# A change to a kernel

A Trainium2 kernel in Tile for eight cores. Each change is traced through the code before it is run; then its result is given, and at the end why.

## The inputs

From the reference program:

~~~python
D_MODEL = 1024
BATCH = 1
SEQ = 128
DEPTH = 2
DEC_BATCH = 1
DEC_SEQ = 1024
PAST_LEN = 128
GRID_W = 64
EXPAND = 2
D_INNER = EXPAND * D_MODEL
N_MIXERS = 2
N_FGROUPS = 8
FG_DIM = D_INNER // N_FGROUPS
N_LRU_HEADS = 8
LRU_HEAD_DIM = D_INNER // N_LRU_HEADS
LRU_C = 8.0
CONV_W = 4
CONV_LEFT = 2
EPS = 1e-6
POS_BASE = 10000.0
kernel_name = "hybrid_fnet_rglru_diffusion_step"
_drawn_inputs = setup_float32
def setup_float32(seed: int = 0) -> dict:
    key = jax.random.key(0)
    ks = iter(jax.random.split(key, 40))
    nrm = lambda shape, s: jax.random.normal(next(ks), shape, jnp.float32) * s
    D, DI = D_MODEL, D_INNER
    def lam_init():
        u = jax.random.uniform(next(ks), (2, DI), jnp.float32, 0.9, 0.999)
        p = u ** (1.0 / LRU_C)
        return jnp.log(p) - jnp.log1p(-p)
    return {
        "x_prompt": nrm((BATCH, SEQ, D), 1.0),
        "x_sample": nrm((DEC_BATCH, DEC_SEQ, D), 1.0),
        "state_lru_1": nrm((DEC_BATCH, 2, DI), 0.5),
        "c": nrm((DEC_BATCH, D), 1.0),
        "c_ctx": nrm((D,), 1.0),
        "norm_g_0": 1.0 + nrm((D,), 0.02),
        "w_ada_0": nrm((D, 3 * D), 0.5 * D ** -0.5),
        "b_ada_0": nrm((3 * D,), 0.02),
        "w_in_0": nrm((D, 2 * DI), D ** -0.5),
        "w_fmix_0": nrm((N_FGROUPS, FG_DIM, FG_DIM), FG_DIM ** -0.5),
        "b_fmix_0": nrm((DI,), 0.02),
        "w_out_0": nrm((DI, D), DI ** -0.5),
        "norm_g_1": 1.0 + nrm((D,), 0.02),
        "w_ada_1": nrm((D, 3 * D), 0.5 * D ** -0.5),
        "b_ada_1": nrm((3 * D,), 0.02),
        "w_in_1": nrm((D, 2 * DI), D ** -0.5),
        "conv_w_1": nrm((CONV_W, DI), CONV_W ** -0.5),
        "conv_b_1": nrm((DI,), 0.02),
        "w_rgate_1": nrm((2, N_LRU_HEADS, LRU_HEAD_DIM, LRU_HEAD_DIM), LRU_HEAD_DIM ** -0.5),
        "b_rgate_1": nrm((2, DI), 0.02),
        "w_igate_1": nrm((2, N_LRU_HEADS, LRU_HEAD_DIM, LRU_HEAD_DIM), LRU_HEAD_DIM ** -0.5),
        "b_igate_1": nrm((2, DI), 0.02),
        "lam_1": lam_init(),
        "w_out_1": nrm((DI, D), DI ** -0.5),
        "final_g": 1.0 + nrm((D,), 0.02),
    }
def setup_float32(seed=0):
    import zlib
    import numpy as np
    out = dict(_drawn_inputs(seed))
    spreads = {}
    factors = {'state_lru_1': 3.401,
     'norm_g_0': 8.0,
     'b_ada_0': 4.91,
     'b_fmix_0': 8.0,
     'norm_g_1': 3.249,
     'b_rgate_1': 8.0,
     'b_igate_1': 7.177,
     'final_g': 2.837}
    for name, (base, spread) in spreads.items():
        noise = np.random.default_rng([zlib.crc32(name.encode()), seed]).standard_normal(out[name].shape)
        drawn = base * np.exp(spread * noise) if base else spread * noise
        out[name] = __import__('jax').numpy.asarray(drawn.astype(out[name].dtype))
    for name, factor in factors.items():
        out[name] = (out[name] * factor).astype(out[name].dtype)
    return out
def setup_inputs():
    return {k: jnp.asarray(v).astype(jnp.bfloat16) for k, v in setup_float32(0).items()}
~~~

## The kernel

This version passes the check below. Lines that stand in the diff are not repeated here, as marked.

~~~python
import numpy as np
import ml_dtypes
from contextlib import ExitStack
import concourse.bass as bass
import concourse.tile as tile
from concourse import mybir
BF = mybir.dt.bfloat16
F32 = mybir.dt.float32
ACT = mybir.ActivationFunctionType
ALU = mybir.AluOpType
RG = [list(range(8))]
C8 = ("core_a", "core_b", "hbm")
EPS = 1e-6
def input_shard_spec():
    return {
        "x_prompt": (None, C8, None),
        "x_sample": (None, C8, None),
        "state_lru_1": (None, None, C8),
        "w_ada_0": (None, C8),
        "b_ada_0": (C8,),
        "w_ada_1": (None, C8),
        "b_ada_1": (C8,),
        "w_fmix_0": (C8, None, None),
        "b_fmix_0": (C8,),
        "conv_w_1": (None, C8),
        "conv_b_1": (C8,),
        "w_rgate_1": (None, C8, None, None),
        "b_rgate_1": (None, C8),
        "w_igate_1": (None, C8, None, None),
        "b_igate_1": (None, C8),
        "lam_1": (None, C8),
    }
def _tables():
    bf = ml_dtypes.bfloat16
    n, d = 1024, 1024
    q = d // 4
    omega = 1.0 / (10000.0 ** (np.arange(q, dtype=np.float32) / np.float32(q)))
    t = np.arange(n)
    er = (t // 64)[:, None].astype(np.float32) * omega
    ec = (t % 64)[:, None].astype(np.float32) * omega
    pos = np.concatenate([np.sin(er), np.cos(er), np.sin(ec), np.cos(ec)], -1).astype(bf)
    s = np.arange(512)[:, None].astype(np.float64)
    k = np.arange(513)[None, :].astype(np.float64)
    ph = 2 * np.pi * ((s * k) % 1024) / 1024
    cs = np.concatenate([np.cos(ph), np.sin(ph[:, :512])], 1) / 32.0
    c = np.arange(256)[:, None] * np.arange(256)[None, :] % 256
    chan = np.concatenate([np.cos(2 * np.pi * c / 256), np.sin(2 * np.pi * c / 256)], 1) / 16.0
    p = np.arange(128)[:, None] * np.arange(128)[None, :] % 128
    pr = np.concatenate([np.cos(2 * np.pi * p / 128), -np.sin(2 * np.pi * p / 128)], 1) / np.sqrt(128.0)
    alt = np.ones((1, 513))
    alt[0, 1::2] = -1
    alt /= 32.0
    return dict(
        pos=pos, cs=cs.astype(bf), chan=chan.astype(bf), pr=pr.astype(bf), alt=alt.astype(bf),
        idb=np.eye(128).astype(bf), idf=np.eye(128).astype(np.float32),
        ones=np.ones((128, 128)).astype(bf),
    )
def kernel(tc, ins, outs):
    nc = tc.nc
    T = {k: nc.inline_tensor(v, name="tab_" + k) for k, v in _tables().items()}
    dep = mybir.DependencyInfo(mybir.DependencyClass.Sync, mybir.DependencyReason.DATA)
    ET = mybir.EngineType
    with ExitStack() as top:
        sb = top.enter_context(tc.sbuf_pool(name="sb", bufs=1))
        wb = top.enter_context(tc.sbuf_pool(name="wb", bufs=2))
        PP = {}
        pstack = top.enter_context(ExitStack())
        def psum_phase(n, **bufs):
            pstack.close()
# ... lines 70 to 82 stand in the diff
            return cur[0].tile(shape, dt, name=name)
        def W(shape, dt, name, **kw):
            return cur[1].tile(shape, dt, name=name, **kw)
        def off(c):
            return 512 * (c // 3) + 144 * (c % 3)
        BANKS = ((0, 3), (3, 3), (6, 2))
        mall = [S([128, 24, 2], F32, f"mall{i}") for i in range(2)]
        hall = [L([128, 8, 2, 144], BF, f"hall{i}") for i in range(4)]
        y0a = [L([128, 8, 144], BF, f"y0a{t}") for t in range(2)]
        es = top.enter_context(ExitStack())
        cc = es.enter_context(tc.collective(replica_groups=RG, shared_outs=[x[:] for x in (*mall, *hall, *y0a)], sems=8))
        sems = list(cc.sems)
        top.enter_context(tc.manual_schedule(engines={ET.PE, ET.Activation, ET.DVE, ET.SP}))
        def xchg(dst, src, gather):
            sem = sems.pop(0)
            if gather:
                kw = dict(repeat="R p f -> S p R f")
            else:
                kw = dict(rearrange="R p S f -> S p R f")
            inc = cc.remote_dma_broadcast_einops(dst, src, remote_sem=sem, **kw)
            cc.wait_inc(sem, inc, acquire=[dst])
            return cc.last_trigger
        def after(d, t):
            tc.add_manual_dep(d.ins, t.ins.name, dep, reason="order")
            return d
        V_ = nc.vector
        A_ = nc.scalar
        mm = nc.tensor.matmul
        ld = nc.sync.dma_start
        def r128(ap):
            return ap.rearrange("(a p) -> a p", p=128)
        def kp(ap):
            return ap.rearrange("(k p) n -> p k n", p=128)
        prA = S([27, 128], BF, "prA")
        prB = S([47, 128], BF, "prB")
        idb = S([128, 128], BF, "idb")
        xs = L([128, 1024], BF, "xs")
        xp = L([16, 1024], BF, "xp")
        pos = L([128, 1024], BF, "pos")
        wada = [L([128, 8, 384], BF, f"wada{i}") for i in range(2)]
        for r0, ap in ((0, r128(ins["c"][0, :])), (8, r128(ins["c_ctx"][:]))):
            A_.dma_start(prA[r0:r0 + ap.shape[0], :], ap)
        A_.dma_start(idb[:], T["idb"][:, :])
        A_.dma_start(prA[16:19, :], r128(ins["b_ada_0"][:]))
        A_.dma_start(prA[19:27, :], r128(ins["norm_g_0"][:]))
        ld(xs[:], ins["x_sample"][0, :, :])
        ld(xp[:], ins["x_prompt"][0, :, :])
        pid = nc.sync.partition_id()
        ld(pos[:], T["pos"][bass.ds(pid * 128, 128), :])
        ld(wada[0][:], kp(ins["w_ada_0"][:, :]))
        w0 = kp(ins["w_in_0"][:, :])
        wu0 = L([128, 8, 256], BF, "wu0")
        wz0 = L([128, 8, 256], BF, "wz0")
        ld(wu0[:], w0[:, :, bass.ds(pid * 256, 256)])
        wfm = L([128, 2, 256], BF, "wfm")
        ld(wfm[:], kp(ins["w_fmix_0"][0, :, :]))
        chan = L([128, 2, 512], BF, "chan")
        ld(chan[:], kp(T["chan"][:, :]))
        def memset(shape, dt, name, v):
            t = S(shape, dt, name)
            nc.gpsimd.memset(t[:], v)
            return t
        epst = memset([128, 1], F32, "epst", EPS)
        ss = memset([128, 2], F32, "ss", 1024.0)
        ones = memset([128, 128], BF, "ones", 1.0)
        def preload(name):
            tc.keep_in_program_order(A_.preload_act_table_set(name))
        preload("natural_log_exp_and_others")
# ... lines 151 to 172 stand in the diff
                       start=k == 0, stop=k == 7)
            mo = S([128, 3, 2], F32, f"mo{i}")
            V_.tensor_tensor(mo[:], ps[:, 0:6].rearrange("p (t j) -> p t j", j=2),
                             bias.unsqueeze(2).broadcast_to([128, 3, 2]), ALU.add)
            xchg(mall[i][:].rearrange("p (r t) j -> p r (t j)", r=8), mo[:].rearrange("p t j -> p (t j)"), True)
        def gscale(i, g):
# ... lines 179 to 189 stand in the diff
        xn = L([128, 1024], BF, "xn")
        xpn = L([16, 1024], BF, "xpn")
        V_.tensor_scalar(xn[:, 0:512], xpos[:, 0:512], ss[:, 0:1], None, ALU.mult)
# ... lines 193 to 201 stand in the diff
            nc.tensor.transpose(ps[:, o:o + 16], xpn[:, f0:f0 + 128], idb[0:16, 0:16])
        gs0 = gscale(0, pA[:, 19:27])
        sh0 = mall[0][:, 0:8, :]
        for q in range(4):
            for c in (2 * q, 2 * q + 1):
                for j, sl in ((0, slice(16, 144)), (1, slice(0, 16))):
                    src = pts[q][:, 144 * (c % 2):144 * (c % 2) + 144][:, sl]
                    if q % 2:
                        A_.activation(h0[:, c, sl], src, ACT.Identity, bias=sh0[:, c, j:j + 1], scale=gs0[:, c, j:j + 1])
                    else:
                        V_.tensor_scalar(h0[:, c, sl], src, gs0[:, c, j:j + 1], sh0[:, c, j:j + 1], ALU.mult, ALU.add)
# ... lines 213 to 218 stand in the diff
        prt = L([128, 256], BF, "prt")
        ld(prt[:], T["pr"][:, :])
        alt = L([1, 513], BF, "alt")
        ld(alt[:], T["alt"][:, :])
        ld(wada[1][:], kp(ins["w_ada_1"][:, :]))
        for r0, ap in [(0, r128(ins["norm_g_1"][:])), (8, r128(ins["final_g"][:])), (16, r128(ins["b_ada_1"][:])),
                       (19, r128(ins["b_fmix_0"][:])), (29, r128(ins["conv_b_1"][:]))]:
            ld(prB[r0:r0 + ap.shape[0], :], ap)
        for r0, nm in [(21, "conv_w_1"), (31, "b_rgate_1"), (35, "b_igate_1"), (39, "lam_1")]:
            ap = ins[nm][:, :].rearrange("d (t p) -> (d t) p", p=128)
            ld(prB[r0:r0 + ap.shape[0], :], ap)
        ld(prB[43:47, :], ins["state_lru_1"][0, :, :].rearrange("d (t p) -> (d t) p", p=128))
        wo0 = wb.tile([128, 16, 1024], BF, name="w32")
        wo_src = ins["w_out_0"][:, :].rearrange("(ct p) n -> p ct n", p=128)
        for g in range(4):
            ld(wo0[:, 4 * g:4 * g + 4, :], wo_src[:, 4 * g:4 * g + 4, :])
        wr = [[None, None], [None, None]]
        for gi, nm in enumerate(("w_rgate_1", "w_igate_1")):
            for d in range(2):
                w = S([128, 2, 256], BF, f"wg{gi}{d}")
                ld(w[:], kp(ins[nm][d, 0, :, :]))
# ... lines 240 to 270 stand in the diff
                    mm_h(up[t], wu0, t, k, k == 0, k == 7)
        uT = [L([128, 1153], BF, f"uT{t}") for t in range(2)]
        Ue = [L([128, 512], BF, f"Ue{t}") for t in range(2)]
# ... lines 274 to 312 stand in the diff
        pB = transp_rows(prB, 47, "pB")
        ada(1, pB[:, 16:19])
        y0s = [L([128, 8, 144], BF, f"y0s{t}") for t in range(2)]
        trigs = []
        for t in range(2):
# ... lines 318 to 347 stand in the diff
        after(ld(wu1[:, 0:2, :], w1[:, 0:2, 0:2048]), trigs[0])
        for g in (1, 2, 3):
            after(ld(wu1[:, 2 * g:2 * g + 2, :], w1[:, 2 * g:2 * g + 2, 0:2048]), trigs[1])
        def lam_consts():
            lam = pB[:, 39:43]
            e1 = S([128, 4], F32, "e1")
            A_.activation(e1[:], lam, ACT.Abs)
            A_.activation(e1[:], e1[:], ACT.Exp, scale=-1.0)
            A_.activation(e1[:], e1[:], ACT.Ln, bias=1.0)
            sp = S([128, 4], F32, "sp")
            V_.tensor_scalar(sp[:], lam, -1.0, 0.0, ALU.mult, ALU.max)
            V_.tensor_tensor(sp[:], sp[:], e1[:], ALU.add)
            sp4n = S([128, 4], F32, "sp4n")
            sp2 = S([128, 4], F32, "sp2")
            V_.tensor_scalar(sp4n[:], sp[:], -4.0, None, ALU.mult)
            V_.tensor_scalar(sp2[:], sp[:], 2.0, None, ALU.mult)
            bh = S([128, 8], F32, "bh")
            V_.tensor_scalar(bh[:], pB[:, 31:39], 0.5, None, ALU.mult)
            diag = S([128, 8, 128], BF, "diag")
# ... lines 367 to 374 stand in the diff
                for r in range(8):
                    mm(ps[b][:, 144 * (c - c0):144 * (c - c0) + 144], lhsT=wo[:, 2 * r + t, 128 * c:128 * c + 128], rhs=ya[:, r, :],
                       start=t == 0 and r == 0 and c == c0, stop=t == 1 and r == 7 and c == c0 + n - 1)
        def out_evac(ps, gate, xin, xout, b):
            c0, n = BANKS[b]
            for c in range(c0, c0 + n):
# ... lines 381 to 387 stand in the diff
        preload("natural_log_exp_and_others")
        sp4n, sp2, bh, diag = lam_consts()
        gs1 = gscale(1, pB[:, 0:8])
        for b in range(3):
# ... lines 392 to 420 stand in the diff
        es.close()
# ... lines 422 to 435 stand in the diff
            ps = banks()
# ... lines 437 to 478 stand in the diff
                for r in range(c0, c0 + n):
                    for k in range(8):
                        mm(ps[:, off(r):off(r) + 144], lhsT=wz1[:, k, (2 * r + t) * 128:(2 * r + t) * 128 + 128],
                           rhs=h1[:, k, :], start=k == 0 and r == c0, stop=k == 7 and r == c0 + n - 1)
            return ps
        def z_silu(t, ps):
# ... lines 485 to 492 stand in the diff
                for o0, n in ((0, 512), (512, 512), (1024, 128)):
                    mm(ps[:, o0:o0 + n], lhsT=wr[gi][d][:, k, 128 * jt:128 * jt + 128], rhs=uc[k][:, o0:o0 + n],
                       start=k == 0, stop=k == 1)
            return ps
        st = S([128, 4], F32, "st")
        y1s = [L([128, 8, 144], BF, f"y1s{t}") for t in range(2)]
        un = {}
        yd = {}
        def gates(jt, d):
            x = 2 * d + jt
            rp = gate_mm(0, d, jt)
            tr = W([128, 1152], F32, name="tr")
            A_.activation(tr[:], rp[:, 0:1152], ACT.Tanh, bias=bh[:, x:x + 1], scale=0.5)
            ip = gate_mm(1, d, jt)
            ti = W([128, 1152], BF, name="ti")
            A_.activation(ti[:], ip[:, 0:1152], ACT.Tanh, bias=bh[:, 4 + x:5 + x], scale=0.5)
            a = W([128, 1152], F32, name="a")
            A_.activation(a[:], tr[:], ACT.Exp, bias=sp4n[:, x:x + 1], scale=sp4n[:, x:x + 1])
            q = W([128, 1152], BF, name="q")
            A_.activation(q[:], tr[:], ACT.Tanh, bias=sp2[:, x:x + 1], scale=sp2[:, x:x + 1])
            iu = W([128, 1152], BF, name="iu")
            V_.scalar_tensor_tensor(iu[:], ti[:], 1.0, uc[jt][:], ALU.add, ALU.mult)
            V_.scalar_tensor_tensor(iu[:], a[:], 1.0, iu[:], ALU.add, ALU.mult)
            un[jt, d] = (a, q, iu)
        def root(jt, d):
            q = un[jt, d][1]
            A_.activation(q[:], q[:], ACT.Sqrt, scale=0.25)
        def scan(jt, d):
            x = 2 * d + jt
            a, q, iu = un[jt, d]
            V_.tensor_tensor(iu[:], iu[:], q[:], ALU.mult)
            y = W([128, 1152], BF, name=f"y{d}")
            init = pB[:, 43 + x:44 + x]
            def rv(z, s0, e0):
                return z[:, s0:e0][:, ::-1] if d else z[:, s0:e0]
            V_.tensor_tensor_scan(rv(y, 0, 1024), rv(a, 0, 1024), rv(iu, 0, 1024), init, ALU.mult, ALU.add)
            V_.tensor_tensor_scan(rv(y, 1024, 1152), rv(a, 1024, 1152), rv(iu, 1024, 1152), 0.0, ALU.mult, ALU.add)
            e = 1024 if d else 1151
            nc.gpsimd.tensor_copy(st[:, x:x + 1], y[:, e:e + 1])
            yd[jt, d] = y
        def y_out(jt):
            for s0, s1, o0, o1 in ((0, 1024, 16, 144), (1024, 1152, 0, 16)):
                V_.tensor_tensor(y1s[jt][:, :, o0:o1], yd[jt, 0][:, s0:s1].rearrange("p (r s) -> p r s", r=8),
                                 yd[jt, 1][:, s0:s1].rearrange("p (r s) -> p r s", r=8), ALU.add)
            xchg(y1a[jt][:], y1s[jt][:], False)
        yz = []
        def gated(t):
            o = L([128, 8, 144], BF, f"yz{t}")
            V_.tensor_tensor(o[:], y1a[t][:], g1[t][:], ALU.mult)
            yz.append(o)
        gates(0, 0)
        gates(0, 1)
        root(0, 0)
        root(0, 1)
        scan(0, 0)
        scan(0, 1)
        y_out(0)
        gates(1, 0)
        gates(1, 1)
        root(1, 0)
        root(1, 1)
        zp = [z_mm(0), z_mm(1)]
        z_silu(0, zp[0])
        z_silu(1, zp[1])
        preload("natural_log_exp_and_others")
        scan(1, 0)
        gated(0)
        scan(1, 1)
        y_out(1)
        xchg(sta[:], st[:], True)
        psum_phase(3, bk=8)
        po = banks()
        for b in range(3):
            out_mm(wo1, yz[0], po, 0, b)
# ... lines 567 to 575 stand in the diff
            for c in range(c0, c0 + n):
                V_.tensor_scalar(xf[:, c, :], xT[0][:, c, :], pB[:, 8 + c:9 + c], None, ALU.mult)
                nc.tensor.transpose(pn[0][:, 128 * c:128 * c + 128], xf[:, c, 16:144], idb[:])
                nc.tensor.transpose(pn[1][0:16, 128 * c:128 * c + 128], xf[:, c, 0:16], idb[:])
        ps, = banks(1)
        for c in range(8):
            mm(ps[:, 0:1], lhsT=sq[:, c, 16:144], rhs=ones[:, 0:1], start=c == 0, stop=c == 7)
        for c in range(8):
            mm(ps[:, 1:2], lhsT=sq[:, c, 0:128], rhs=ones[:, 0:1], start=c == 0, stop=c == 7)
        rr = S([128, 2], F32, "rr")
        A_.activation(rr[:], ps[:, 0:2], ACT.Ln, bias=epst[:], scale=1.0 / 1024)
        A_.activation(rr[:], rr[:], ACT.Exp, scale=-0.5)
        fs = L([128, 1024], BF, "fs")
        fp_ = L([16, 1024], BF, "fp_")
        V_.tensor_scalar(fs[:, 0:512], pn[0][:, 0:512], rr[:, 0:1], None, ALU.mult)
        xchg(fins[0][:], fs[:, 0:512], True)
        A_.activation(fp_[:], pn[1][0:16, :], ACT.Copy, scale=rr[0:16, 1:2])
        V_.tensor_scalar(fs[:, 512:1024], pn[0][:, 512:1024], rr[:, 0:1], None, ALU.mult)
        xchg(fins[1][:], fs[:, 512:1024], True)
        xchg(finp[:], fp_[:], True)
        stp = S([128, 2, 8, 2], F32, "stp")
        V_.tensor_copy(stp[:], sta[:].rearrange("p r (d t) -> p d r t", d=2))
        ps, = banks(1)
        nc.tensor.transpose(ps[0:32, 0:128], stp[:].rearrange("p d r t -> p (d r t)"), idf[:])
        sto = S([32, 128], BF, "sto")
        V_.tensor_copy(sto[:], ps[0:32, 0:128])
        ld(outs[2][0, :, :].rearrange("d (a p) -> (d a) p", p=128), sto[:])
        ys = outs[1][0, :, :].rearrange("(r p) f -> p r f", p=128)
        for hh in range(2):
            ld(ys[:, :, 512 * hh:512 * hh + 512], fins[hh][:])
        ld(outs[0][0, :, :].rearrange("(r p) f -> p r f", p=16), finp[:])
~~~

## The check

Each version is built for the chip and then run in the instruction-level simulator with its race detector on. The run must end, and the outputs must be finite and agree with the reference within bounds. A version can fail by a data race, a semaphore race, a deadlock, NaN or inf, wrong values, a read of memory that it has not written, or a refusal by the build. The simulator fills memory that was never written with NaN and refuses most reads of bytes that still belong to an earlier tile. Tile gives a tile its slot at its first write; tiles of one tag take their slots in the order in which the code first writes them, while other ready work may be reordered; a deadlock over slots is found when the kernel is built. The race detector takes semaphore waits and drains, with what follows from them, as order. Queue order serves between TensorE's matmuls and transposes, except in the row-tile case below; on another engine it does not order a compute instruction's write after an earlier compute instruction's read, whatever the distance. It also counts as data races, when nothing orders them, two engines on one PSUM bank and 32-partition quadrant, reads included; two matmuls from different row tiles of one tiling mode into one bank and quadrant; and two Pool instructions in which different Q7 cores both read or both write the same 16 partitions, the cores being counted from each operand's start partition. A wait on an engine's compute instruction covers its earlier compute instructions. Most reads of SBUF or PSUM bytes last written under another tensor's name are refused, padding included.

## Change 1, to the kernel above

~~~diff
--- before.py
+++ after.py
@@ -70,13 +70,15 @@
             PP.clear()
             for k, b in bufs.items():
                 PP[k] = pstack.enter_context(tc.psum_pool(name=f"{k}{n}", bufs=b, reuse_waits="tile"))
-        psum_phase(0, big=2, sm=2)
+        psum_phase(0, bk=8)
         l0 = ExitStack()
         cur = [l0.enter_context(tc.sbuf_pool(name="l0", bufs=1)), l0.enter_context(tc.sbuf_pool(name="w0", bufs=2))]
-        def big(dt=F32):
-            return PP["big"].tile([128, 1536 if dt == F32 else 3072], dt, name="big")
-        def sm(dt=F32):
-            return PP["sm"].tile([128, 512 if dt == F32 else 1024], dt, name="sm")
+        def big():
+            return PP["big"].tile([128, 1536], F32, name="big")
+        def bank(dt=F32):
+            return PP["bk"].tile([128, 512 if dt == F32 else 1024], dt, name="bk")
+        def banks(n=3):
+            return [bank() for _ in range(n)]
         def S(shape, dt, name):
             return sb.tile(shape, dt, name=name)
         def L(shape, dt, name):
@@ -151,22 +153,27 @@
         idf = S([128, 128], F32, "idf")
         V_.tensor_copy(idf[:], idb[:])
         def transp_rows(src, n, name):
-            ps = sm(BF)
+            ps = bank(BF)
             nc.tensor.transpose(ps[:, 0:n], src[0:n, :], idb[0:n, 0:n])
             o = S([128, n], F32, name)
             V_.tensor_copy(o[:], ps[:, 0:n])
             return o
+        junk = L([128, 1024], BF, "junk")
+        xpos = L([128, 1024], F32, "xpos")
         pA = transp_rows(prA, 27, "pA")
         cm = S([128, 16], F32, "cm")
         V_.tensor_scalar(cm[:], pA[:, 0:16], -80.0, None, ALU.max)
+        V_.tensor_tensor(xpos[:], xs[:], pos[:], ALU.add)
         A_.activation(cm[:], cm[:], ACT.Exp, scale=-1.0)
+        A_.activation(junk[0:16, :], xp[:], ACT.Square, accum_out=ss[0:16, 1:2])
+        A_.activation(junk[:], xpos[:], ACT.Square, accum_out=ss[:, 0:1])
         V_.tensor_scalar(cm[:], cm[:], 1.0, None, ALU.add)
         V_.reciprocal(cm[:], cm[:])
         scT = S([128, 16], BF, "scT")
         V_.tensor_tensor(scT[:], cm[:], pA[:, 0:16], ALU.mult)
         scv = scT[:].rearrange("p (j k) -> p k j", j=2)
         def ada(i, bias):
-            ps = sm()
+            ps = bank()
             for t in range(3):
                 for k in range(8):
                     mm(ps[:, 2 * t:2 * t + 2], lhsT=wada[i][:, k, 128 * t:128 * t + 128], rhs=scv[:, k, :],
@@ -179,11 +186,6 @@
             gs = S([128, 8, 2], F32, f"gs{i}")
             V_.scalar_tensor_tensor(gs[:], mall[i][:, 8:16, :], 1.0, g.unsqueeze(2).broadcast_to([128, 8, 2]), ALU.add, ALU.mult)
             return gs
-        junk = L([128, 1024], BF, "junk")
-        xpos = L([128, 1024], F32, "xpos")
-        A_.activation(junk[0:16, :], xp[:], ACT.Square, accum_out=ss[0:16, 1:2])
-        V_.tensor_tensor(xpos[:], xs[:], pos[:], ALU.add)
-        A_.activation(junk[:], xpos[:], ACT.Square, accum_out=ss[:, 0:1])
         A_.activation(ss[:], ss[:], ACT.Ln, bias=epst[:], scale=1.0 / 1024)
         A_.activation(ss[:], ss[:], ACT.Exp, scale=-0.5)
         ada(0, pA[:, 16:19])
@@ -193,9 +195,7 @@
         V_.tensor_scalar(xpn[:], xp[:], ss[0:16, 1:2], None, ALU.mult)
         V_.tensor_scalar(xn[:, 512:1024], xpos[:, 512:1024], ss[:, 0:1], None, ALU.mult)
         h0 = L([128, 8, 144], BF, "h0")
-        pts = [sm(BF), sm(BF)]
-        pb = big(BF)
-        pts += [pb[:, 0:1024], pb[:, 1024:2048]]
+        pts = [bank(BF) for _ in range(4)]
         for c in range(8):
             ps, o, f0 = pts[c // 2], 144 * (c % 2), 128 * c
             nc.tensor.transpose(ps[:, o + 16:o + 144], xn[:, f0:f0 + 128], idb[:])
@@ -213,6 +213,24 @@
             trig = xchg(hall[q][:].rearrange("p r k f -> p r (k f)"),
                         h0[:, 2 * q:2 * q + 2, :].rearrange("p k f -> p (k f)"), True)
         preload("silu_and_others")
+        xT = [S([128, 8, 144], F32, f"xT{i}") for i in range(2)]
+        AB = L([128, 2, 512], BF, "AB")
+        for it in range(2):
+            ps = bank()
+            for ab in range(2):
+                for k in range(2):
+                    mm(ps[:, 256 * ab:256 * ab + 256],
+                       lhsT=chan[:, k, 256 * ab + 128 * it:256 * ab + 128 * it + 128], rhs=wfm[:, k, :], start=k == 0, stop=k == 1)
+            V_.tensor_copy(AB[:, it, :], ps[:])
+        for h in range(2):
+            ps = bank()
+            for c in range(4):
+                nc.tensor.transpose(ps[:, 128 * c:128 * c + 128], xpos[:, 128 * (4 * h + c):128 * (4 * h + c) + 128], idf[:])
+            V_.tensor_copy(xT[0][:, 4 * h:4 * h + 4, 16:144], ps[:].rearrange("p (c s) -> p c s", c=4))
+        ps = bank(BF)
+        for c in range(8):
+            nc.tensor.transpose(ps[:, 16 * c:16 * c + 16], xp[:, 128 * c:128 * c + 128], idb[0:16, 0:16])
+        V_.tensor_copy(xT[0][:, :, 0:16], ps[:, 0:128].rearrange("p (c s) -> p c s", c=8))
         after(ld(wz0[:], w0[:, :, bass.ds(pid * 256 + 2048, 256)]), trig)
         cst = L([128, 4, 1025], BF, "cst")
         ld(cst[:], kp(T["cs"][:, :]))
@@ -240,31 +258,12 @@
                 wr[gi][d] = w
         w1 = kp(ins["w_in_1"][:, :])
         wu1 = wb.tile([128, 8, 2048], BF, name="w32")
-        xT = [S([128, 8, 144], F32, f"xT{i}") for i in range(2)]
-        AB = L([128, 2, 512], BF, "AB")
-        for it in range(2):
-            ps = sm()
-            for ab in range(2):
-                for k in range(2):
-                    mm(ps[:, 256 * ab:256 * ab + 256],
-                       lhsT=chan[:, k, 256 * ab + 128 * it:256 * ab + 128 * it + 128], rhs=wfm[:, k, :], start=k == 0, stop=k == 1)
-            A_.copy(AB[:, it, :], ps[:])
-        for h in range(2):
-            ps = sm()
-            for c in range(4):
-                nc.tensor.transpose(ps[:, 128 * c:128 * c + 128], xpos[:, 128 * (4 * h + c):128 * (4 * h + c) + 128], idf[:])
-            V_.tensor_copy(xT[0][:, 4 * h:4 * h + 4, 16:144], ps[:].rearrange("p (c s) -> p c s", c=4))
-        ps = sm(BF)
-        for c in range(8):
-            nc.tensor.transpose(ps[:, 16 * c:16 * c + 16], xp[:, 128 * c:128 * c + 128], idb[0:16, 0:16])
-        V_.tensor_copy(xT[0][:, :, 0:16], ps[:, 0:128].rearrange("p (c s) -> p c s", c=8))
         def mm_h(ps, w, t, k, start, stop):
             q, kk = divmod(k, 2)
             for hf in range(2):
-                mm(ps[:, 512 * hf:512 * hf + 512], lhsT=w[:, k, 128 * t:128 * t + 128],
-                   rhs=hall[q][:, 4 * hf:4 * hf + 4, kk, 16:144], start=start, stop=stop)
-            mm(ps[:, 1024:1152], lhsT=w[:, k, 128 * t:128 * t + 128], rhs=hall[q][:, :, kk, 0:16], start=start, stop=stop)
-        up = [big(), big()]
+                mm(ps[hf][:], lhsT=w[:, k, 128 * t:128 * t + 128], rhs=hall[q][:, 4 * hf:4 * hf + 4, kk, 16:144], start=start, stop=stop)
+            mm(ps[2][:, 0:128], lhsT=w[:, k, 128 * t:128 * t + 128], rhs=hall[q][:, :, kk, 0:16], start=start, stop=stop)
+        up = [banks(), banks()]
         for q in range(4):
             for t in range(2):
                 for k in (2 * q, 2 * q + 1):
@@ -274,39 +273,41 @@
         Uo = [L([128, 512], BF, f"Uo{t}") for t in range(2)]
         for t in range(2):
             nc.gpsimd.memset(uT[t][:, 1024:1025], 0.0)
-            A_.copy(uT[t][:, 512:1024], up[t][:, 512:1024])
-            V_.tensor_copy(uT[t][:, 0:512], up[t][:, 0:512])
-            V_.tensor_copy(uT[t][:, 1025:1153], up[t][:, 1024:1152])
+            A_.copy(uT[t][:, 512:1024], up[t][1][:])
+            V_.tensor_copy(uT[t][:, 0:512], up[t][0][:])
+            A_.copy(uT[t][:, 1025:1153], up[t][2][:, 0:128])
             rev = uT[t][:, 513:1025][:, ::-1]
             V_.tensor_tensor(Ue[t][:], uT[t][:, 0:512], rev, ALU.add)
             V_.tensor_tensor(Uo[t][:], uT[t][:, 0:512], rev, ALU.subtract)
         g0 = []
         def zgate(t):
-            zp = big()
+            zp = banks()
             for k in range(8):
                 mm_h(zp, wz0, t, k, k == 0, k == 7)
             g = W([128, 1152], BF, name="g0")
-            A_.activation(g[:], zp[:, 0:1152], ACT.Silu)
+            A_.activation(g[:, 1024:1152], zp[2][:, 0:128], ACT.Silu)
+            for hf in range(2):
+                A_.activation(g[:, 512 * hf:512 * hf + 512], zp[hf][:], ACT.Silu)
             g0.append(g)
         zgate(0)
         V = L([128, 4, 512], BF, "V")
         for m in range(4):
-            ps = sm()
+            ps = bank()
             for eo, U in ((0, Ue), (1, Uo)):
                 for t in range(2):
                     mm(ps[:, 256 * eo:256 * eo + 256], lhsT=U[t][:, 128 * m:128 * m + 128],
                        rhs=AB[:, t, 256 * eo:256 * eo + 256], start=t == 0, stop=t == 1)
-            if m >= 2:
+            if m == 3:
                 A_.copy(V[:, m, :], ps[:])
             else:
                 V_.tensor_copy(V[:, m, :], ps[:])
         v5 = L([1, 256], BF, "v5")
-        ps = sm()
+        ps = bank()
         for t in range(2):
             mm(ps[0:1, 0:256], lhsT=uT[t][:, 512:513], rhs=AB[:, t, 0:256], start=t == 0, stop=t == 1)
         V_.tensor_copy(v5[:], ps[0:1, 0:256])
         Vp = L([128, 512], BF, "Vp")
-        ps = sm()
+        ps = bank()
         for t in range(2):
             mm(ps[:], lhsT=uT[t][:, 1025:1153], rhs=AB[:, t, :], start=t == 0, stop=t == 1)
         A_.copy(Vp[:], ps[:])
@@ -318,30 +319,29 @@
             if t:
                 zgate(1)
             g = g0[t]
-            fp = big()
             bf_ = pB[:, 19 + t:20 + t]
-            pp = sm()
+            pp, fq, fp = banks()
             mm(pp[:, 0:128], lhsT=Vp[:, 128 * t:128 * t + 128], rhs=prt[:, 0:128], start=True, stop=False)
             mm(pp[:, 0:128], lhsT=Vp[:, 256 + 128 * t:384 + 128 * t], rhs=prt[:, 128:256], start=False, stop=True)
+            l5 = v5[0:1, 128 * t:128 * t + 128]
             for m in range(4):
-                mm(fp[:, 1024:1536], lhsT=V[:, m, 256 + 128 * t:384 + 128 * t], rhs=cst[:, m, 513:1025], start=m == 0, stop=m == 3)
+                mm(pp[:, 128:129], lhsT=V[:, m, 128 * t:128 * t + 128], rhs=cst[:, m, 512:513], start=m == 0, stop=False)
+            mm(pp[:, 128:129], lhsT=l5, rhs=alt[0:1, 0:1], start=False, stop=True)
             for m in range(4):
-                lw = V[:, m, 128 * t:128 * t + 128]
-                mm(fp[:, 512:513], lhsT=lw, rhs=cst[:, m, 512:513], start=m == 0, stop=False)
-                mm(fp[:, 0:512], lhsT=lw, rhs=cst[:, m, 0:512], start=m == 0, stop=False)
-            lw = v5[0:1, 128 * t:128 * t + 128]
-            mm(fp[:, 512:513], lhsT=lw, rhs=alt[0:1, 0:1], start=False, stop=True)
-            mm(fp[:, 0:512], lhsT=lw, rhs=alt[0:1, 0:512], start=False, stop=True)
-            Pb = W([128, 513], BF, name="Pb")
+                mm(fq[:], lhsT=V[:, m, 256 + 128 * t:384 + 128 * t], rhs=cst[:, m, 513:1025], start=m == 0, stop=m == 3)
+            for m in range(4):
+                mm(fp[:], lhsT=V[:, m, 128 * t:128 * t + 128], rhs=cst[:, m, 0:512], start=m == 0, stop=False)
+            mm(fp[:], lhsT=l5, rhs=alt[0:1, 0:512], start=False, stop=True)
+            Pb = W([128, 512], BF, name="Pb")
             Qs = W([128, 512], BF, name="Qs")
+            Y = W([128, 1024], BF, name="Y0")
             V_.scalar_tensor_tensor(y0s[t][:, :, 0:16], pp[:, 0:128].rearrange("p (r s) -> p r s", r=8), bf_,
                                     g[:, 1024:1152].rearrange("p (r s) -> p r s", r=8), ALU.add, ALU.mult)
-            V_.tensor_copy(Qs[:], fp[:, 1024:1536])
-            A_.activation(Pb[:], fp[:, 0:513], ACT.Identity, bias=bf_)
-            Y = W([128, 1024], BF, name="Y0")
+            V_.tensor_scalar(Y[:, 512:513], pp[:, 128:129], bf_, None, ALU.add)
+            V_.tensor_copy(Qs[:], fq[:])
+            A_.activation(Pb[:], fp[:], ACT.Identity, bias=bf_)
             V_.tensor_tensor(Y[:, 0:512], Pb[:, 0:512], Qs[:], ALU.subtract)
             V_.tensor_tensor(Y[:, 513:1024][:, ::-1], Pb[:, 1:512], Qs[:, 1:512], ALU.add)
-            V_.tensor_copy(Y[:, 512:513], Pb[:, 512:513])
             V_.tensor_tensor(y0s[t][:, :, 16:144], Y[:].rearrange("p (r s) -> p r s", r=8),
                              g[:, 0:1024].rearrange("p (r s) -> p r s", r=8), ALU.mult)
             trigs.append(xchg(y0a[t][:], y0s[t][:], False))
@@ -367,8 +367,6 @@
             for i in range(8):
                 V_.tensor_scalar(diag[:, i, :], idb[:], pB[:, 21 + i:22 + i], None, ALU.mult)
             return sp4n, sp2, bh, diag
-        def banks(n=3):
-            return [PP["bk"].tile([128, 512], F32, name="bk") for _ in range(n)]
         def out_mm(wo, ya, ps, t, b):
             c0, n = BANKS[b]
             for c in range(c0, c0 + n):
@@ -381,7 +379,6 @@
                 o = ps[b][:, 144 * (c - c0):144 * (c - c0) + 144]
                 V_.scalar_tensor_tensor(xout[:, c, 16:144], o[:, 16:144], gate[:, c, 0:1], xin[:, c, 16:144], ALU.mult, ALU.add)
                 V_.scalar_tensor_tensor(xout[:, c, 0:16], o[:, 0:16], gate[:, c, 1:2], xin[:, c, 0:16], ALU.mult, ALU.add)
-        psum_phase(1, bk=8)
         po = banks()
         for b in range(3):
             out_mm(wo0, y0a[0], po, 0, b)
@@ -392,29 +389,18 @@
             out_mm(wo0, y0a[1], po, 1, b)
         sh1 = mall[1][:, 0:8, :]
         gate1 = mall[1][:, 16:24, :]
-        xg = L([128, 8, 144], F32, "xg")
+        xg = S([128, 8, 146], BF, "xg")
         sq = L([128, 8, 144], BF, "sq")
         h1 = S([128, 8, 144], BF, "h1")
-        JS = ((0, slice(16, 144), 128), (1, slice(0, 16), 16))
+        R = S([128, 146], F32, "R")
+        nc.gpsimd.memset(R[:, 144:146], 1.0)
+        V_.tensor_copy(xg[:, :, 144:146], sh1)
         for b, (c0, n) in enumerate(BANKS):
             out_evac(po, mall[0][:, 16:24, :], xT[0], xT[1], b)
             A_.activation(sq[:, c0:c0 + n, :], xT[1][:, c0:c0 + n, :], ACT.Square)
-            for j, sl, w in JS:
+            for j, sl, w in ((0, slice(16, 144), 128), (1, slice(0, 16), 16)):
                 V_.tensor_tensor(xg[:, c0:c0 + n, sl], xT[1][:, c0:c0 + n, sl],
                                  gs1[:, c0:c0 + n, j:j + 1].broadcast_to([128, n, w]), ALU.mult)
-        ps, = banks(1)
-        for c in range(8):
-            mm(ps[:, 0:144], lhsT=ones[:], rhs=sq[:, c, :], start=c == 0, stop=c == 7)
-        R = L([128, 144], F32, "R")
-        A_.activation(R[:], ps[:, 0:144], ACT.Ln, bias=epst[:], scale=1.0 / 1024)
-        A_.activation(R[:], R[:], ACT.Exp, scale=-0.5)
-        for b, (c0, n) in enumerate(BANKS):
-            V_.tensor_tensor(xg[:, c0:c0 + n, :], xg[:, c0:c0 + n, :], R[:].unsqueeze(1).broadcast_to([128, n, 144]), ALU.mult)
-            for c in range(c0, c0 + n):
-                A_.activation(h1[:, c, 16:144], xg[:, c, 16:144], ACT.Identity, bias=sh1[:, c, 0:1])
-            V_.tensor_tensor(h1[:, c0:c0 + n, 0:16], xg[:, c0:c0 + n, 0:16],
-                             sh1[:, c0:c0 + n, 1:2].broadcast_to([128, n, 16]), ALU.add)
-        preload("exp_and_others")
         wz1 = wb.tile([128, 8, 2048], BF, name="w32")
         for g in range(3):
             ld(wz1[:, :, 512 * g:512 * g + 512], w1[:, :, 2048 + 512 * g:2560 + 512 * g])
@@ -422,14 +408,14 @@
         l0.close()
         cur[0] = top.enter_context(tc.sbuf_pool(name="l1", bufs=1, reuse_waits="tile"))
         cur[1] = top.enter_context(tc.sbuf_pool(name="w1", bufs=2, reuse_waits="tile"))
-        u1a = [L([128, 8, 144], BF, f"u1a{t}") for t in range(2)]
+        u1a = [L([128, 8, 146], BF, f"u1a{t}") for t in range(2)]
         y1a = [L([128, 8, 144], BF, f"y1a{t}") for t in range(2)]
         sta = S([128, 8, 4], F32, "sta")
         fins = [L([128, 8, 512], BF, f"fins{h}") for h in range(2)]
         finp = L([16, 8, 1024], BF, "finp")
         cc = top.enter_context(tc.collective(replica_groups=RG, shared_outs=[x[:] for x in (*u1a, *y1a, *fins, finp, sta)], sems=8))
         sems = list(cc.sems)
-        u1s = [L([128, 8, 144], BF, f"u1s{t}") for t in range(2)]
+        u1s = [L([128, 8, 146], BF, f"u1s{t}") for t in range(2)]
         g1 = [L([128, 8, 144], BF, f"g1{t}") for t in range(2)]
         trigs = []
         for t in range(2):
@@ -437,42 +423,60 @@
             def u_mm(r, k):
                 b = r // 3
                 c0, n = BANKS[b]
-                mm(ps[b][:, 144 * (r - c0):144 * (r - c0) + 144], lhsT=wu1[:, k, 256 * r + 128 * t:256 * r + 128 * t + 128],
-                   rhs=h1[:, k, :], start=k == 0 and r == c0, stop=k == 7 and r == c0 + n - 1)
+                mm(ps[b][:, 146 * (r - c0):146 * (r - c0) + 146], lhsT=wu1[:, k, 256 * r + 128 * t:256 * r + 128 * t + 128],
+                   rhs=xg[:, k, :], start=k == 0 and r == c0, stop=k == 7 and r == c0 + n - 1)
             if t == 0:
+                pss = bank()
                 for k in range(8):
                     for r in range(8):
                         u_mm(r, k)
+                    for c in {5: range(6), 7: range(6, 8)}.get(k, ()):
+                        mm(pss[:, 0:144], lhsT=ones[:], rhs=sq[:, c, :], start=c == 0, stop=c == 7)
+                A_.activation(R[:, 0:144], pss[:, 0:144], ACT.Ln, bias=epst[:], scale=1.0 / 1024)
+                A_.activation(R[:, 0:144], R[:, 0:144], ACT.Exp, scale=-0.5)
+                preload("exp_and_others")
             else:
                 for r in range(8):
                     for k in range(8):
                         u_mm(r, k)
             for b, (c0, n) in enumerate(BANKS):
-                (A_.copy if b == 1 else V_.tensor_copy)(u1s[t][:, c0:c0 + n, :].rearrange("p r s -> p (r s)"), ps[b][:, 0:144 * n])
+                V_.tensor_tensor(u1s[t][:, c0:c0 + n, :], ps[b][:, 0:146 * n].rearrange("p (r s) -> p r s", r=n),
+                                 R[:].unsqueeze(1).broadcast_to([128, n, 146]), ALU.mult)
             trigs.append(xchg(u1a[t][:], u1s[t][:], False))
         after(ld(wz1[:, :, 1536:2048], w1[:, :, 3584:4096]), trigs[1])
         wo1 = wb.tile([128, 16, 1024], BF, name="w32")
         wo1_src = ins["w_out_1"][:, :].rearrange("(ct p) n -> p ct n", p=128)
         for g in range(4):
             after(ld(wo1[:, 4 * g:4 * g + 4, :], wo1_src[:, 4 * g:4 * g + 4, :]), trigs[1])
-        uc = []
+        xn1 = W([128, 1152], F32, name="tr")[:].rearrange("p (c s) -> p c s", c=8)
+        for b, (c0, n) in enumerate(BANKS):
+            V_.tensor_tensor(xn1[:, c0:c0 + n, :], xg[:, c0:c0 + n, 0:144], R[:, 0:144].unsqueeze(1).broadcast_to([128, n, 144]), ALU.mult)
+            for c in range(c0, c0 + n):
+                A_.activation(h1[:, c, 16:144], xn1[:, c, 16:144], ACT.Identity, bias=sh1[:, c, 0:1])
+            V_.tensor_tensor(h1[:, c0:c0 + n, 0:16], xn1[:, c0:c0 + n, 0:16],
+                             sh1[:, c0:c0 + n, 1:2].broadcast_to([128, n, 16]), ALU.add)
+        uc = [L([128, 1152], BF, f"uc{t}") for t in range(2)]
+        cats = []
+        for t in range(2):
+            cat = L([128, 1158], BF, f"cat{t}")
+            for c0, c1 in ((0, 2), (1026, 1029), (1157, 1158)):
+                nc.gpsimd.memset(cat[:, c0:c1], 0.0)
+            ub = L([128, 2], F32, f"ub{t}")
+            V_.tensor_copy(ub[:], u1a[t][:, 0, 144:146])
+            V_.tensor_scalar(cat[:, 2:1026].rearrange("p (r s) -> p r s", r=8), u1a[t][:, :, 16:144], ub[:, 0:1], None, ALU.add)
+            V_.tensor_scalar(cat[:, 1029:1157].rearrange("p (r s) -> p r s", r=8), u1a[t][:, :, 0:16], ub[:, 1:2], None, ALU.add)
+            cats.append(cat)
+        for t in range(2):
+            ps = banks()
+            b_ = pB[:, 29 + t:30 + t]
+            for j, (o0, n, i0) in enumerate(((0, 512, 0), (512, 512, 512), (1024, 128, 1027))):
+                for k in range(4):
+                    mm(ps[j][:, 0:n], lhsT=diag[:, 2 * k + t, :], rhs=cats[t][:, i0 + k:i0 + k + n], start=k == 0, stop=k == 3)
+                if j == 1:
+                    V_.tensor_scalar(uc[t][:, o0:o0 + n], ps[j][:, 0:n], b_, None, ALU.add)
+                else:
+                    A_.activation(uc[t][:, o0:o0 + n], ps[j][:, 0:n], ACT.Identity, bias=b_)
         psum_phase(2, big=2)
-        def conv(t):
-            cat = L([128, 1158], BF, f"cat{t}")
-            nc.gpsimd.memset(cat[:, 0:2], 0.0)
-            nc.gpsimd.memset(cat[:, 1026:1029], 0.0)
-            nc.gpsimd.memset(cat[:, 1157:1158], 0.0)
-            V_.tensor_copy(cat[:, 2:1026].rearrange("p (r s) -> p r s", r=8), u1a[t][:, :, 16:144])
-            V_.tensor_copy(cat[:, 1029:1157].rearrange("p (r s) -> p r s", r=8), u1a[t][:, :, 0:16])
-            ps = big()
-            for o0, n, i0 in ((0, 512, 0), (512, 512, 512), (1024, 128, 1027)):
-                for k in range(4):
-                    mm(ps[:, o0:o0 + n], lhsT=diag[:, 2 * k + t, :], rhs=cat[:, i0 + k:i0 + k + n], start=k == 0, stop=k == 3)
-            u = L([128, 1152], BF, f"uc{t}")
-            b_ = pB[:, 29 + t:30 + t]
-            A_.activation(u[:, 0:512], ps[:, 0:512], ACT.Identity, bias=b_)
-            V_.tensor_scalar(u[:, 512:1152], ps[:, 512:1152], b_, None, ALU.add)
-            uc.append(u)
         def z_mm(t):
             ps = big()
             for b, (c0, n) in enumerate(BANKS):
@@ -485,8 +489,6 @@
             A_.activation(g1[t][:, 0:6, :].rearrange("p (b r) s -> p b (r s)", b=2),
                           ps[:, 0:1024].rearrange("p (b f) -> p b f", b=2)[:, :, 0:432], ACT.Silu)
             A_.activation(g1[t][:, 6:8, :].rearrange("p r s -> p (r s)"), ps[:, 1024:1312], ACT.Silu)
-        conv(0)
-        conv(1)
         def gate_mm(gi, d, jt):
             ps = big()
             for k in range(2):
@@ -567,9 +569,9 @@
         gated(1)
         for b in range(3):
             out_mm(wo1, yz[1], po, 1, b)
-        sq = W([128, 8, 144], BF, name="fsq", bufs=1)
-        xf = W([128, 8, 144], BF, name="xf", bufs=1)
-        pn = [PP["bk"].tile([128, 1024], BF, name="bk") for _ in range(2)]
+        sq = W([128, 1152], BF, name="q")[:].rearrange("p (c s) -> p c s", c=8)
+        xf = W([128, 1152], BF, name="iu")[:].rearrange("p (c s) -> p c s", c=8)
+        pn = [bank(BF) for _ in range(2)]
         for b, (c0, n) in enumerate(BANKS):
             out_evac(po, gate1, xT[1], xT[0], b)
             A_.activation(sq[:, c0:c0 + n, :], xT[0][:, c0:c0 + n, :], ACT.Square)
~~~

### Trace

1. The hunks, in order.
- Phase 0: `psum_phase(0, bk=8)` replaces `big=2, sm=2`. `bank` and `banks` become global, and `big` becomes F32 only.
- `transp_rows` and `ada` use tag `bk`. The `junk`/`xpos` work moves up.
- `pts` becomes four banks.
- The `xT`, `AB` and transpose block moves above the `wz0` load, and the `AB` copy moves to DVE.
- `mm_h` takes three banks. The `up`, `zgate`, `V`, `v5` and `Vp` hunks follow it.
- Fourier output: `pp, fq, fp = banks()`, column 512 goes to `pp[:, 128:129]`, and `Pb` shrinks to 512.
- `psum_phase(1)` is dropped.
- `xg` becomes bf16 [128,8,146] in `sb`, `R` becomes [128,146] in `sb`, and `sq` stays `L`. The normalisation is deferred past the u matmul.
- `u1a` and `u1s` widen to 146. The `sq` sum moves into the u loop, `h1` is built later through tag `tr`, and conv moves ahead of phase 2.
- The final `sq` and `xf` reuse tags `q` and `iu`.

2. Phase 0 banks. Each `bk` tile is 2048 bytes, F32 512 or BF 1024, so eight tiles fill the eight banks. First writes run pA (1), ada (2), pts (3 to 6), AB (7, 8). The xpos transposes need slots 1 and 2, which `V_.tensor_copy(o[:]...)` and the `mo` add release. The xp bank needs one of pts, which the `h0` evacuation releases. `up` takes six. `zgate(0)` needs three more, nine in all, so its third waits for a `uT` copy that stands earlier on ACT or DVE. Every wait points to an earlier instruction, so no slot cycle appears.

3. Moved statistics. `xpos` is written by `V_.tensor_tensor(xpos[:], xs[:], pos[:], ALU.add)` before the second Square reads it. `ss` is set by the Pool memset, and then the accumulators write columns 1 and 0. The added DVE instruction sits between two `cm` steps that do not touch `xpos`. This closes.

4. Moved `AB`. `chan` and `wfm` are loaded above. Each bank holds two groups, columns 0:256 and then 256:512, each complete before the next start. The Trainium skill's PSUM page says a first matmul clears bits and not data, so the finished half survives. `xp` and `idf` are written before the transposes, and `trig` exists before `after(ld(wz0...))`.

5. `mm_h`. For hf=0 the rhs is 4×128 = 512 columns into `ps[0]`, hf=1 likewise into `ps[1]`, and 8×16 = 128 go into `ps[2]`. Each bank has one group, k=0 to 7. The copies into `uT` cover 0:512, 512:1024 and 1025:1153, and column 1024 is the memset. The Silu pieces cover 0:1152 of `g`.

6. Fourier banks. In `pp`, columns 0:128 finish with `stop=True`, then column 128 starts at m=0 and ends on `l5` with `alt[0:1, 0:1]`. Is entry 0 the right sign for k=512? 512 is even, so it is +1/32. First writes go pp, fq, fp, as allocated. `Y` gets 0:512, 512:513 and 513:1024, so all 1024 are written before the product. The bias scalar is F32 and each DVE op has at most one PSUM tensor. This closes.

7. Without phase 1, `po` takes three `bk` slots. The t=0 accumulation stays open in them until t=1, and only those matmuls write these banks. `BANKS` gives 432, 432 and 288 columns. This closes.

8. Deferred norm. `R[:, 144:146]` is set to 1 by Pool and columns 0:144 by ACT. `xg[:, :, 144:146]` holds `sh1`, and columns 0:144 come from the `gs1` products in both ranges. The matmul gives W·xg, and times R this is W·xn with W·sh in the last two columns. 146×3 = 438 ≤ 512. Start appears once per bank, at k=0, r=c0, and the other column ranges find clear bits and overwrite. For t=1 the order is r outer, and the same flags serve.

9. Receive side. The exchange carries 146 per row and both tiles have that shape. `ub` takes sender 0, and every sender multiplies the same `sh1` by the receiver's columns at the receiver's r index, so the receiver's row from each sender agrees. Index 0 goes to the 128 sample columns and 1 to the 16 prompt columns, matching `JS`. The extra bf16 rounding of `u1s` before the shift is of bf16 size, so no large value error follows.

10. Conv. `cat` is complete: memsets 0:2, 1026:1029, 1157:1158 and data 2:1026, 1029:1157. The last read is 1027+3+128 = 1158, in bounds. Three banks per t, evacuated by ACT, DVE, ACT; with u's banks these are released in order before `psum_phase(2, big=2)`.

11. Late `h1`. `xn1` in tag `tr` has 1152 F32, and `R` and `xg` live in `sb`. `h1` is first read in `z_mm`, after its writes. The final `sq` and `xf` views of `q` and `iu` are fifth tiles of two-slot tags, and the slots' earlier users end in `scan(1, ...)`.

12. Lifetimes across `l0.close()`. Which names written in `l0` are read after it? `xg`, `R`, `h1`, `xT`, `diag`, `mall` and `ones` are in `sb`; `wu1` is in `wb`. `sq = L([128, 8, 144], BF, "sq")` is allocated while `cur[0]` is `l0`. Before the change its only readers stood above `l0.close()`. Now the reader is `mm(pss[:, 0:144], lhsT=ones[:], rhs=sq[:, c, :], ...)`, inside the u loop, at k=5 for c 0 to 5 and at k=7 for c 6 and 7. Between the two stand `l0.close()` and the opening of `l1` and `w1` with `reuse_waits="tile"`, which hand those bytes to new tiles.

13. Could order alone save that read? `u1s` is written through `R`, which needs `pss`, and `xn1` also needs `R`, so those writes come late. The `cat` memsets on Pool need no data, and Pool is outside `manual_schedule`, so they wait only on the slot below them. Whether `cat` lies over `sq` cannot be formed from the lines. If the release of `sq` were made to follow every accessor, even after the close, the read would be held safe; the lines do not show that. What they show is a tile used after its pool gave its bytes away.

14. Space. `l0` loses 4608 and 576 bytes, `sb` gains 2336 and 584, and `w1` loses `fsq` and `xf`. The peak falls, so no refusal comes from size.

15. Weighing. The arithmetic, banks, flags and slot order close. The fault left is the `sq` read after its pool is closed, met on every schedule at k=5 of t=0. The likely form is a refused read of memory that no longer belongs to `sq`. A pass remains possible if releases follow later accessors.

Verdict before the run: it reads memory that it has not written, or goes out of bounds (chance of passing: 40 in 100).

### Result

The version passed the check.

## Why change 1 passed

A near version was refused by the build:

~~~text
ValueError: Not enough space for pool "w1" with 45 kb per partition, max_allocated=0 in MemoryType.SB. There was 43.71875 kb per partition left
Pool allocated at kernel.py:467
~~~

From that version to this one:

~~~diff
--- before.py
+++ after.py
@@ -449,5 +449,5 @@
         for g in range(4):
             after(ld(wo1[:, 4 * g:4 * g + 4, :], wo1_src[:, 4 * g:4 * g + 4, :]), trigs[1])
-        xn1 = L([128, 8, 144], F32, "xn1")
+        xn1 = W([128, 1152], F32, name="tr")[:].rearrange("p (c s) -> p c s", c=8)
         for b, (c0, n) in enumerate(BANKS):
             V_.tensor_tensor(xn1[:, c0:c0 + n, :], xg[:, c0:c0 + n, 0:144], R[:, 0:144].unsqueeze(1).broadcast_to([128, n, 144]), ALU.mult)
@@ -570,6 +570,6 @@
         for b in range(3):
             out_mm(wo1, yz[1], po, 1, b)
-        sq = W([128, 8, 144], BF, name="fsq", bufs=1)
-        xf = W([128, 8, 144], BF, name="xf", bufs=1)
+        sq = W([128, 1152], BF, name="q")[:].rearrange("p (c s) -> p c s", c=8)
+        xf = W([128, 1152], BF, name="iu")[:].rearrange("p (c s) -> p c s", c=8)
         pn = [bank(BF) for _ in range(2)]
         for b, (c0, n) in enumerate(BANKS):
~~~

It holds most narrowly on space. The near version's message asks 45 kb for `w1` with 43.71875 kb left, 1.28125 kb short.

Per partition, two slots each: `tr` and `a` take 9216 bytes each, while `ti`, `q`, `iu`, `y0` and `y1` take 4608 each. That makes 41472 bytes, 40.5 kb. The near version's `fsq` and `xf`, 2304 each with `bufs=1`, bring it to exactly 45.

`sq = W([128, 1152], BF, name="q")` and its `iu` twin remove that 4.5 kb. `xn1 = W([128, 1152], F32, name="tr")` takes another 4608 bytes out of `l1`, so about 48.2 kb should be left. Either half alone would have fitted by this count (not run).

The borrowed slots are legal. Each view is taken of a tile with the shape and dtype of its tag's other tiles. `xn1` is the first of five `tr` tiles, read by the `h1` lines before `gates(0, 1)` takes its slot. The final `sq` and `xf` are fifth in their tags, and their slots' earlier tiles are last read in `scan(1, 0)`.

The `sq` read after `l0.close()` likely holds because Tile, by its documented design, makes a tile's release depend on all its accessors. The run shows no fault there; it does not show the mechanism.

On a chip. No chip run of this version is shown, and a pass in the simulator leaves that open.

The trace in hindsight. Step 12 went wrong. From `l0.close()` standing above `mm(pss[:, 0:144], lhsT=ones[:], rhs=sq[:, c, :], ...)` it took the bytes as lost, treating a pool's close in Python as an event in the program. Step 13 named the rule that would save the read, a release following every accessor, and set it aside, though Tile's documented release does depend on all accessors and the new pools carry `reuse_waits="tile"`. Step 15 then called the fault "met on every schedule", which step 13's own doubt contradicts.

Step 14 reached the right answer by a loose sum. The loss in `l0` does not help `w1`, which opens after `l0` closes. What counts there is +2920 bytes in `sb`, +128 for `u1a` and `u1s`, the small `ub` tiles (16 bytes before padding), and −4608 in `w1`: a net fall of roughly 1.5 kb. The tight pool was never totalled from its tags.

Step 11 placed `xn1` in `tr` without following the slot to `gates(0, 1)`.

To carry over. When a Tile change moves a read past its pool's close, ask what the release of that tile waits for before calling the bytes lost. When temporaries move between pools that are open together, total the last-opened pool tag by tag, slots times largest tile.
